# Nine-stage stack of gated FFN and mixer layers with modulated norms

A Trainium2 kernel in raw Bass, and a series of changes to it. Each change is traced through the code, then its result is given.

The kernel runs nine stages over 256 tokens of width 1024, six gated FFNs and three mixers, and streams the weights in numbered units through three `raw` slots filled by the sync queue. For each unit the scalar engine copies `raw` into a float32r high part, the vector engine subtracts that to get a low part, and the tensor engine multiplies with both parts. `load(n)` reuses a slot once `lo_done` shows that unit n-3 has been split. A fourth slot, `raw[:, 3, :]`, carries the modulation units from (0, 8) on in the order of `ada_no`: `load_ada` waits until `ada_used` counts every lower number, and the vector engine's `ada` waits on `raw_full[3]` for its own number. Each engine follows its own queue, and semaphores order the queues against one another.

## The inputs

The reference program's inputs, by name, type and shape:

~~~text
x: float32 [1, 256, 1024]
c: float32 [1, 1024]
ada_w: float32 [2, 1024, 9216]
ada_b: float32 [2, 9216]
norm_g: float32 [2, 3, 1024]
ffn_w_gate: float32 [2, 2, 1024, 2816]
ffn_w_up: float32 [2, 2, 1024, 2816]
ffn_w_down: float32 [2, 2, 2816, 1024]
w_in: float32 [2, 1024, 9728]
conv_w: float32 [2, 3, 1024]
w_conv_out: float32 [2, 1024, 1024]
w_attn_out: float32 [2, 512, 1024]
w_o: float32 [2, 1024, 1024]
rel_bias: float32 [32, 24]
final_g: float32 [1024]
ffn1_pre_g_2: float32 [1, 1024]
ffn1_w1_2: float32 [1, 1024, 2816]
ffn1_w3_2: float32 [1, 1024, 2816]
ffn1_w2_2: float32 [1, 2816, 1024]
ffn1_post_g_2: float32 [1, 1024]
mix_pre_g_2: float32 [1, 1024]
w_in_2: float32 [1, 1024, 3584]
conv_w_2: float32 [1, 4, 1024]
conv_b_2: float32 [1, 1024]
rg_a_w_2: float32 [1, 16, 64, 64]
rg_a_b_2: float32 [1, 1024]
rg_x_w_2: float32 [1, 16, 64, 64]
rg_x_b_2: float32 [1, 1024]
lru_lambda_2: float32 [1, 1024]
w_lru_out_2: float32 [1, 1024, 1024]
attn_sinks_2: float32 [1, 16]
rel_bias_2: float32 [32, 16]
w_attn_out_2: float32 [1, 1024, 1024]
w_gate_2: float32 [1, 1024, 2048]
b_gate_2: float32 [1, 2048]
w_o_2: float32 [1, 1024, 1024]
mix_post_g_2: float32 [1, 1024]
ffn2_pre_g_2: float32 [1, 1024]
ffn2_w1_2: float32 [1, 1024, 2816]
ffn2_w3_2: float32 [1, 1024, 2816]
ffn2_w2_2: float32 [1, 2816, 1024]
ffn2_post_g_2: float32 [1, 1024]
~~~

## The kernel

This version passes the check below. Parts that the changes do not touch are left out, as marked.

~~~python
import math
from contextlib import ExitStack
import concourse.bass as bass
from concourse import mybir
F32 = mybir.dt.float32
F32R = mybir.dt.float32r
ALU = mybir.AluOpType
ACT = mybir.ActivationFunctionType
AX = mybir.AxisListType.X
P = 128
T = 256
D = 1024
KC = D // P
FF = 2816
UC = 256
NG = FF // UC
DEPTH = 2
HD = 64
QKV = 1536
EPS = 1e-6
NEG = -1e30
ADA_UNITS = 3 * D // UC
STAGES = ("ffn", "mix1", "ffn", "ffn", "mix1", "ffn", "ffn", "mix2", "ffn")
UNITS = {"ffn": 3 * NG, "mix1": 48, "mix2": 34}
BASE = [sum(UNITS[k] for k in STAGES[:s]) for s in range(len(STAGES))]
NORMS = len(STAGES)
STEPS = 16
TAIL_AT1, TAIL_AT2 = 30, 14
V_ADA = 0
V_NORM = 72
V_C = 120
V_CONV = 200
V_FINAL = 248
# ... lines 34 to 36 left out
V_BA = 344
V_BX = 352
V_LAM = 360
V_BG = 368
def up_unit(i, kh):
    return kh if i == 0 else 3 * i - 1 + kh
def down_unit(i):
    return 3 * i + 4 if i < NG - 1 else 3 * NG - 1
def is_up(s, k):
    return STAGES[s] == "ffn" and k not in [down_unit(i) for i in range(NG)]
def slot_tables():
    slot, prev, full, last = [], [], [], {}
    raws = [32, 32, 32]
    for s, kind in enumerate(STAGES):
        for k in range(UNITS[kind]):
            n = len(slot)
            if kind == "ffn" and k % 4 == 3 or kind != "ffn" and k == UNITS[kind] - 1:
                c = 3
            else:
                c = min(range(3), key=lambda q: last.get(q, -1))
            slot.append(c)
            prev.append(last.get(c, -1))
            last[c] = n
            raws[n % 3] += 32 if is_up(s, k) else 16
            full.append(raws[n % 3])
    return slot, prev, full
SLOT, PREV, RAW_FULL = slot_tables()
def ada_no(p, u):
    return u - 8 if p == 0 else 4 + (p - 1) * ADA_UNITS + u
def ffn_ada(s):
    if s == 0:
        units, twice = [(0, u) for u in range(8, 12)] + [(1, u) for u in range(12)], (1, 2, 3, 4, 5, 6)
    elif s in (2, 3):
        units, twice = [(s + 1, u) for u in range(12)], (3, 6)
    else:
        return [None] * NG, [None] * NG
    units = iter(units)
    mid, end = [None] * NG, [None] * NG
    for i in range(NG - 1):
        mid[i] = next(units) if i in twice else None
        end[i] = next(units)
    return mid, end
def stat_events():
    ev = [("n", 0, t) for t in range(2)]
    for s in range(NORMS):
        for t in range(2):
            ev += [("f", s, t)] if s == 5 else []
            ev += [("p", s, t)] if s >= 6 else []
            ev += [("n", s + 1, t)] if s < 8 else []
    return {e: i for i, e in enumerate(ev)}
STAT = stat_events()
def x_ready(s, t, h, final=False):
    c = 4 * s + (4 if s > 5 else 0)
    if s == 5:
        return c + 4 * t + (2 if final else 0) + h + 1
    return c + 2 * t + h + 1
def build(nc, a, out):
    ctx = ExitStack()
    with ctx:
        def sb(name, shape, dt=F32, where=None):
            return (where or ctx).enter_context(nc.sbuf_tensor(name, shape, dt))
        def sem(name):
            return ctx.enter_context(nc.semaphore(name))
        scr1 = nc.dram_tensor("bias_lines_1", (24, 384), F32, kind="Internal").ap()
        scr2 = nc.dram_tensor("bias_lines_2", (16, 384), F32, kind="Internal").ap()
# ... lines 102 to 124 left out
        spare = sb("spare", [P, 1])
        rstd = sb("rstd", [P, len(STAT)])
        negm = sb("negm", [P, 4, 2])
        ssum = sb("ssum", [P, 4, 2])
# ... lines 129 to 133 left out
        def hid(v, i):
            return v[:, 2 * (i % 2):2 * (i % 2) + 2, :]
        with ExitStack() as r:
            S = sb("S", [P, 2, 768], F32, r)
            pT = sb("pT", [P, 768], F32, r)
            B = sb("B", [P, 2, 768], F32, r)
            otok = sb("otok", [P, 2, 2, P], F32, r)
        with ExitStack() as r:
            w3 = sb("w3", [P, 2, 2048], F32R, r)
            ones_w = sb("ones_w", [P, P], F32, r)
            rowsq = sb("rowsq", [P, len(STAT), 4], F32, r)
            modt = sb("modt", [P, 16], F32, r)
            nsc = sb("nsc", [P, KC], F32, r)
# ... lines 147 to 186 left out
        def norm_tiles(A):
            return (xn_a, ub_a) if A in (1, 4, 7, 8) else (xn_b, ub_b)
# ... lines 189 to 193 left out
        def parts_of(n):
            c = SLOT[n]
            return (hi[:, c, :], lo[:, c, :]) if c < 3 else (w3[:, 0, :], w3[:, 1, :])
        hs = f3[:, :].rearrange("p (t f) -> p t f", t=2)
        sg = f1[:, :].rearrange("p (t f) -> p t f", t=2)
        PA = ctx.enter_context(nc.psum_tensor("PA", [P, 1024], F32))
        PB = ctx.enter_context(nc.psum_tensor("PB", [P, 1024], F32))
        PC = ctx.enter_context(nc.psum_tensor("PC", [P, 2048], F32))
        prod = [PA[:, 0:512], PA[:, 512:1024], PC[:, 1536:2048]]
        MOD = PB[:, 512:528]
        SC = PC[:, 0:1024]
        PT = PB[:, 0:768]
        OB = PC[:, 1024:1280]
        OT = PC[:, 1280:1536]
        RA = PB[:, 512:1024]
        RX = PC[:, 1536:2048]
        def pair(i):
            return PB if i % 2 else PA
        def turned(i):
            return pair(i)[:, :].rearrange("p (t x) -> p t x", t=2)[:, :, 0:UC].rearrange("p t (f q) -> p t f q", f=2)
        def by_tile(h):
            return h.rearrange("p f (t q) -> p t f q", t=2)
# ... lines 216 to 262 left out
        def tail_banks(tail, wide):
            n, out_ = 0, []
            for kind, j in tail:
                if kind == "ya" and wide:
                    out_.append(PC[:, 0:1024])
                else:
# ... lines 269 to 281 left out
        def width(s):
            return P if s % 2 == 0 else 2 * P
# ... lines 284 to 290 left out
        def _(sp):
            def load(n, *srcs):
                if n >= 3:
                    sp.wait_ge(lo_done, n - 2)
                elif n == 1:
                    sp.wait_ge(ada_p, 3)
                else:
                    sp.wait_ge(ada_d, 3 + n // 2)
                dst = raw[:, n % 3, :].rearrange("p (k f) -> p k f", k=srcs[0].shape[1])
                w = srcs[0].shape[2]
                for g, src in enumerate(srcs):
                    sp.dma_start(dst[:, :, g * w:(g + 1) * w], src).then_inc(raw_full[n % 3], 16)
            def load_ada(unit):
                if unit is None:
                    return
                p, u = unit
                n = ada_no(p, u)
                if n:
                    sp.wait_ge(ada_used, n)
                else:
                    sp.wait_ge(ada_p, 4)
                sp.dma_start(raw[:, 3, :].rearrange("p (k f) -> p k f", k=KC),
                             ada_v[p // 3][:, :, (p % 3) * 3 * D + u * UC:(p % 3) * 3 * D + (u + 1) * UC])\
                    .then_inc(raw_full[3], 16)
            def ffn(s, g_v, u_v, d_v):
                b = BASE[s]
                mid, end = ffn_ada(s)
                def up(i, kh):
                    rows_, c = slice(4 * kh, 4 * kh + 4), slice(i * UC, (i + 1) * UC)
                    load(b + up_unit(i, kh), g_v[:, rows_, c], u_v[:, rows_, c])
                up(0, 0)
                up(0, 1)
                up(1, 0)
                up(1, 1)
                load(b + down_unit(0), d_v[0])
                for i in range(NG):
                    load_ada(mid[i])
                    if i + 2 < NG:
                        up(i + 2, 0)
                        up(i + 2, 1)
                    elif i + 2 == NG:
                        load(b + down_unit(NG - 1), d_v[NG - 1])
                    load_ada(end[i])
                    if i + 2 < NG:
                        load(b + down_unit(i + 1), d_v[i + 1])
            def tail(s, at, units, srcs, wo, ada):
                for n, (kind, j) in enumerate(units):
                    view, c0, w = srcs[kind]
                    load(BASE[s] + at + n, view[:, :, c0 + j * w:c0 + (j + 1) * w])
                    if ada and 2 <= n <= 12 and n % 2 == 0:
                        load_ada((ada, 5 + n // 2))
                for j in range(4):
                    load(BASE[s] + at + len(units) + j, wo[:, 2 * j:2 * j + 2, :])
            def mixer(s, l):
                b = BASE[s]
                for n in range(6):
                    e = n % 2
                    load(b + n, win_v[l][:, 4 * e:4 * e + 4, 2 * QKV + n // 2 * 512:2 * QKV + (n // 2 + 1) * 512])
                load_ada((s + 1, 0))
                for n in range(12):
                    c = n % 2 * QKV + n // 2 * UC
                    if n >= 6 and n % 2 == 0:
                        load_ada((s + 1, n // 2 - 2))
                    load(b + 6 + n, win_v[l][:, :, c:c + UC])
                for n in range(12):
                    if n in (0, 2):
                        load_ada((s + 1, 4 + n // 2))
                    c = 3 * QKV + n % 3 * D + n // 3 * UC
                    load(b + 18 + n, win_v[l][:, :, c:c + UC])
                tail(s, TAIL_AT1, TAIL1,
                     {"ga": (win_v[l], 3 * QKV + 4 * D, UC), "ya": (wao_v[l], 0, 512),
                      "gc": (win_v[l], 3 * QKV + 3 * D, UC), "yc": (wco_v[l], 0, UC)}, wo_v[l], s + 1)
            for u in range(8):
                c = u % 4
                if u >= 4:
                    if c % 2:
                        sp.wait_ge(ada_p, c // 2 + 1)
                    else:
                        sp.wait_ge(ada_d, c // 2 + 1)
                sp.dma_start(raw[:, c, :].rearrange("p (k f) -> p k f", k=KC),
                             ada_v[0][:, :, u * UC:(u + 1) * UC]).then_inc(raw_full[c], 16)
            for l in range(DEPTH):
                ffn(3 * l, wg_v[2 * l], wu_v[2 * l], wd_v[2 * l])
                mixer(3 * l + 1, l)
                ffn(3 * l + 2, wg_v[2 * l + 1], wu_v[2 * l + 1], wd_v[2 * l + 1])
            ffn(6, *[v[0] for v in ffn2_v[0]])
            for n, c in enumerate([5, 0, 1, 2, 3, 4, 6, 10, 7, 11, 8, 12, 9, 13]):
                load(BASE[7] + n, win2_v[0][:, :, c * UC:(c + 1) * UC])
            tail(7, TAIL_AT2, TAIL2,
                 {"ga": (wgate2_v[0], D, UC), "ya": (wao2_v[0], 0, UC), "gc": (wgate2_v[0], 0, UC),
# ... lines 381 to 449 left out
        def _(act):
            A = nc.scalar.activation
            def split(n):
                act.wait_ge(raw_full[n % 3], RAW_FULL[n])
                if PREV[n] >= 0:
                    act.wait_ge(unit_done, PREV[n] + 1)
                A(parts_of(n)[0], raw[:, n % 3, :], ACT.Copy).then_inc(hi_done, 1)
            def after(n):
                act.wait_ge(unit_done, n + 1)
            def row_std(e, source, ready, k):
                E = STAT[e]
# ... lines 461 to 470 left out
            def half_of(t):
                return lambda h: x[:, t, h * 512:(h + 1) * 512]
            def norm_x(Aq, t, ready):
                row_std(("n", Aq, t), half_of(t), ready, 1.0)
            def apply(Aq, t):
                ub = norm_tiles(Aq)[1]
                gain, shift = gains(Aq)
                act.wait_ge(tn_done, 4 * Aq + 2 * t + 1)
                if Aq < 6 and t == 0:
                    act.wait_ge(mods_rdy, Aq + 1)
                if t:
                    act.wait_ge(nl_done, Aq * 8 + 4)
                def evict(c):
                    return A(ub[:, c, :], PC[:, t * D + c * P:t * D + (c + 1) * P], ACT.Identity,
                             scale=gain[:, c:c + 1], bias=(z8 if shift is None else shift)[:, c:c + 1])
                def high(j):
                    if j < 2:
# ... lines 488 to 499 left out
                high(3)
            def change(s, between, behind):
                Aq = s + 1
                for t in range(2):
                    if s == 5:
                        row_std(("f", s, t), half_of(t), lambda h: act.wait_ge(x_done, x_ready(s, t, h)), 1.0)
                    if s >= 6:
                        row_std(("p", s, t), lambda h: PC[:, t * D + h * 512:t * D + (h + 1) * 512],
                                lambda h: d_ready(act, s, t, h), 1.0 if s == 7 else 4.0)
                    if s < 8:
                        norm_x(Aq, t, lambda h: act.wait_ge(x_done, x_ready(s, t, h, True)))
                        if t == 0:
                            between()
                        apply(Aq, t)
                if s < 8:
                    behind()
            def ffn(s, fo):
                b = BASE[s]
                def silu(i, t):
                    if t:
                        after(b + up_unit(i, 1))
                    else:
                        act.wait_ge(gu0_done, fo * NG + i + 1)
                    A(sg[:, t, :], pair(i)[:, t * 512:t * 512 + UC], ACT.Silu).then_inc(sil_done, 1)
                def hidden(i):
                    act.wait_ge(hT_done, (fo * NG + i) * 2 + 2)
                    if i > 1:
                        after(b + down_unit(i - 2))
                    A(by_tile(hid(cH, i)), turned(i), ACT.Copy).then_inc(hH_done, 2)
                def hidden_tile(i, t):
                    act.wait_ge(hT_done, (fo * NG + i) * 2 + t + 1)
                    A(by_tile(hid(cH, i))[:, t], turned(i)[:, t], ACT.Copy).then_inc(hH_done, 1)
                split(b + 3)
                silu(0, 0)
                silu(0, 1)
                split(b + 4)
                for i in range(1, NG):
                    split(b + 3 * i + 2)
                    hidden(i - 1)
                    if i < NG - 1:
                        split(b + 3 * i + 3)
                        silu(i, 0)
                        silu(i, 1)
                        split(b + 3 * i + 4)
                if s < 8:
                    split(b + 33)
                silu(NG - 1, 0)
                silu(NG - 1, 1)
                A(spare[:, :], eps[:, 0:1], ACT.Sqrt)
                hidden_tile(NG - 1, 0)
                if s < 8:
                    split(b + 34)
                hidden_tile(NG - 1, 1)
# ... lines 553 to 573 left out
            def chunk_T(n, c, oH):
                act.wait_ge(ot_done, n + 1)
                A(oH[:, c, :], OT, ACT.Copy).then_inc(oh_done, 1)
            def tail(s, at, units, banks, to_gate, gbias, mH, m32, n0, per_chunk):
                b = BASE[s] + at
                for n, (kind, j) in enumerate(units):
                    if n == 0:
                        per_chunk()
                    after(b + n)
                    if kind in ("ga", "gc"):
                        dst = to_gate(kind, j)
                        if gbias is None:
                            A(dst[:, :], banks[n], ACT.Sigmoid).then_inc(sg_done, 1)
                        else:
                            for m in range(2):
                                c = gbias + (KC if kind == "ga" else 0) + 2 * j + m
                                i = A(dst[:, m * T:(m + 1) * T], banks[n][:, m * T:(m + 1) * T],
                                      ACT.Sigmoid, bias=vec[:, c:c + 1])
                            i.then_inc(sg_done, 1)
                    elif kind == "yc":
                        act.wait_ge(m32_done, n0 + j + 1)
                        A(mH[:, 2 * j:2 * j + 2, :].rearrange("p c t -> p (c t)"), m32[:, :], ACT.Copy)\
                            .then_inc(mH_done, 1)
                    split(b + n + 3)
                A(spare[:, :], eps[:, 0:1], ACT.Sqrt)
                split(b + len(units) + 3)
            def mixer_behind(s):
                def behind():
                    A(spare[:, :], eps[:, 0:1], ACT.Silu)
                    split(BASE[s] + 2)
# ... lines 604 to 633 left out
            for t in range(2):
                norm_x(0, t, lambda h: act.wait_ge(x_in, 16))
            split(0)
            apply(0, 0)
# ... lines 638 to 664 left out
                def last_chunk():
                    chunk_T(l * 4 + 3, 3, oH1)
                    conv_high(3)
# ... lines 668 to 689 left out
            def wo_between(s):
                def between():
                    split(BASE[s + 1])
                    split(BASE[s + 1] + 1)
                return between
            def nothing():
                pass
            for l in range(DEPTH):
                s = 3 * l
                ffn(s, 2 * l)
                change(s, nothing, lambda: split(BASE[s + 1] + 2))
                mixer(s + 1, l)
                change(s + 1, wo_between(s + 1), mixer_behind(s + 2))
                ffn(s + 2, 2 * l + 1)
                change(s + 2, nothing, mixer_behind(s + 3))
            ffn(6, 4)
            change(6, nothing, lambda: split(BASE[7] + 2))
            b = BASE[7]
            for n in range(6):
                after(b + n)
                if n == 5:
                    A(k2[:, :, :].rearrange("p c t -> p (c t)"), prod[2], ACT.Copy).then_inc(cv_act, 1)
                elif n:
                    A(q2[:, 2 * n - 2:2 * n, :].rearrange("p c t -> p (c t)"), prod[n % 3], ACT.Copy,
                      scale=HD ** -0.5)
                split(b + n + 3)
            def lru(j, stage):
                if stage == 0:
                    act.wait_ge(lru_v, 6 * j + 1)
                    A(lt, lw, ACT.Tanh, scale=-1.0)
                    A(ra, lw, ACT.Exp).then_inc(lru_a, 1)
                elif stage == 1:
                    act.wait_ge(lru_v, 6 * j + 3)
                    A(lt, lw, ACT.Sqrt).then_inc(lru_a, 1)
# ... lines 724 to 726 left out
            for t in range(STEPS):
                j, i = divmod(t, 4)
                n = 6 + 2 * j
                if j and i in (0, 2):
                    chunk_T(8 + t // 2 - 2, t // 2 - 2, oH2)
                tick(2, 32, 0, t, STEPS)
                if j and i < 3:
                    lru(j - 1, i)
                if i == 1:
# ... lines 736 to 753 left out
            def last_chunks():
# ... lines 755 to 760 left out
                lru(3, 2)
            tail(7, TAIL_AT2, TAIL2, BANK2, lambda kind, j: f1 if kind == "ga" else f2, V_BG,
                 mH2, m322, 8, last_chunks)
            change(7, wo_between(7), mixer_behind(8))
            ffn(8, 5)
            change(8, nothing, nothing)
        @block.vector
        def _(dve):
            V = nc.vector
            def split(n):
                dve.wait_ge(hi_done, n + 1)
                h, l = parts_of(n)
                V.tensor_tensor(l, raw[:, n % 3, :], h.bitcast(F32), ALU.subtract).then_inc(lo_done, 1)
            def after(n):
                dve.wait_ge(unit_done, n + 1)
            def ada_unit(col, slot, full, done):
# ... lines 777 to 783 left out
                i.then_inc(done, 1)
            def ada(unit):
                if unit is not None:
                    ada_unit(unit[1] * UC, 3, (ada_no(*unit) + 3) * 16, ada_used)
            def mods(p):
# ... lines 789 to 795 left out
                dve.drain()
            def gates_in(p):
                dve.wait_ge(gate_mm, p + 1)
                dve.wait_ge(gb_full, (p + 1) * 16)
                V.tensor_tensor(gate_b[:, 0:512], PB[:, 0:512], gate_b[:, 0:512], ALU.add)
                V.tensor_tensor(gate_b[:, 512:1024], PB[:, 512:1024], gate_b[:, 512:1024], ALU.add)\
                    .then_inc(gate_rdy, 1)
            def recip(e):
                E = STAT[e]
# ... lines 805 to 816 left out
            def apply(Aq, t):
# ... lines 818 to 820 left out
                for c in range(4, KC):
                    src = PC[:, t * D + c * P:t * D + (c + 1) * P]
                    if shift is None:
                        i = V.tensor_scalar(ub[:, c, :], src, gain[:, c:c + 1], None, ALU.mult)
                    else:
# ... lines 826 to 834 left out
            def add_gated(s, t):
                for h in range(2):
                    xh = x[:, t, h * 512:(h + 1) * 512]
                    d_ready(dve, s, t, h)
                    dve.drain()
                    V.tensor_tensor(f1[:, :], PC[:, t * D + h * 512:t * D + (h + 1) * 512],
                                    gate_b[:, h * 512:(h + 1) * 512], ALU.mult)
                    dve.drain()
                    V.scalar_tensor_tensor(xh, f1[:, :], 1.0 if STAGES[s] == "mix1" else 0.5, xh,
                                           ALU.mult, ALU.add).then_inc(x_done, 1)
            def final_norm(t):
                rs = recip(("f", 5, t))
                if t == 0:
                    dve.wait_ge(fin_full, 16)
                for h in range(2):
                    xh = x[:, t, h * 512:(h + 1) * 512]
                    V.scalar_tensor_tensor(xh, xh, rs, final_b[:, h * 512:(h + 1) * 512], ALU.mult, ALU.mult)\
                        .then_inc(x_done, 1)
            def add_postnorm(s, t):
                rs = recip(("p", s, t))
                if t == 0:
                    dve.wait_ge(gb_full, (s + 1) * 16)
                for h in range(2):
                    xh = x[:, t, h * 512:(h + 1) * 512]
                    d_ready(dve, s, t, h)
                    dve.drain()
                    V.scalar_tensor_tensor(f1[:, :], PC[:, t * D + h * 512:t * D + (h + 1) * 512], rs,
                                           gate_b[:, h * 512:(h + 1) * 512], ALU.mult, ALU.mult)
                    dve.drain()
                    V.tensor_tensor(xh, xh, f1[:, :], ALU.add).then_inc(x_done, 1)
            def change(s, early, between, behind):
                Aq = s + 1
                for t in range(2):
                    if t == 0:
                        early()
                    if s < 6:
                        add_gated(s, t)
                    else:
                        add_postnorm(s, t)
                    if s == 5:
                        final_norm(t)
                    if s < 8:
                        normed(Aq, t)
                        if t == 0:
                            between()
                            if Aq < 6:
                                mods(Aq)
                        apply(Aq, t)
                if s < 8:
                    behind()
            def ffn(s, fo, first=None):
                b = BASE[s]
                mid, end = ffn_ada(s)
                def mult(i, t):
                    dve.wait_ge(sil_done, (fo * NG + i) * 2 + t + 1)
                    V.tensor_tensor(hs[:, t, :], pair(i)[:, t * 512 + UC:(t + 1) * 512], sg[:, t, :], ALU.mult)\
                        .then_inc(h32_done, 1)
                def low(i):
                    dve.wait_ge(hH_done, (fo * NG + i) * 2 + 2)
                    V.tensor_tensor(by_tile(hid(cL, i)), turned(i), by_tile(hid(cH, i)).bitcast(F32), ALU.subtract)\
                        .then_inc(hL_done, 2)
                def low_tile(i, t):
                    dve.wait_ge(hH_done, (fo * NG + i) * 2 + t + 1)
                    V.tensor_tensor(by_tile(hid(cL, i))[:, t], turned(i)[:, t], by_tile(hid(cH, i))[:, t].bitcast(F32),
                                    ALU.subtract).then_inc(hL_done, 1)
                split(b + 3)
                if first is not None:
                    first()
                mult(0, 0)
                mult(0, 1)
                split(b + 4)
                ada(end[0])
                for i in range(1, NG - 1):
                    split(b + 3 * i + 2)
                    low(i - 1)
                    split(b + 3 * i + 3)
                    ada(mid[i])
                    mult(i, 0)
                    mult(i, 1)
                    if i == 6 and s < 6:
                        gates_in(s)
                    split(b + 3 * i + 4)
                    ada(end[i])
                split(b + 32)
                low(NG - 2)
                if s < 8:
                    split(b + 33)
                mult(NG - 1, 0)
                mult(NG - 1, 1)
                low_tile(NG - 1, 0)
                return lambda: low_tile(NG - 1, 1)
            def tick(blk, st0, s0, k, buse, n=4):
                if k < n:
                    s = s0 + k
                    pr, w = len(parts(blk, s)), width(s)
                    h = s // 2
                    dve.wait_ge(sc_done, st0 + s + 1)
                    if s % 2 == 0:
# ... lines 933 to 935 left out
                    L = S[:, s % 2, 0:pr * w].rearrange("p (g n) -> p g n", g=pr)
                    b = B[:, h % 2, 0:pr * 256].rearrange("p (g n) -> p g n", g=pr)
                    if blk == 2 and s % 2 == 0:
                        V.memset(b[0:64, :, 0:64], NEG)
                        V.memset(b[64:128, :, 192:256], NEG)
# ... lines 941 to 979 left out
            def chunk_T(n, c, oH, oL):
                dve.wait_ge(oh_done, n + 1)
                V.tensor_tensor(oL[:, c, :], OT, oH[:, c, :].bitcast(F32), ALU.subtract)\
                    .then_inc(ol_done, 1)
            def tail(s, at, units, banks, to_gate, mH, mL, m32, ya, wide, n0, sg0, per_chunk, ada_):
                sgn = sg0
                b = BASE[s] + at
                for n, (kind, j) in enumerate(units):
                    if ada_ is not None and n <= 10 and n % 2 == 0:
                        ada((ada_, 6 + n // 2))
                    if n == 0:
                        per_chunk()
                    after(b + n)
                    if kind in ("ga", "gc"):
                        sgn = sgn + 1
                    elif kind == "ya":
                        dve.wait_ge(sg_done, sgn)
                        if wide:
                            for e in range(2):
                                V.tensor_tensor(ya[:, e * 512:(e + 1) * 512], banks[n][:, e * 512:(e + 1) * 512],
                                                to_gate("ga", e)[:, :], ALU.mult)
                        else:
                            V.tensor_tensor(ya[:, :], banks[n], to_gate("ga", j)[:, :], ALU.mult)
                    else:
                        dve.wait_ge(sg_done, sgn)
                        V.tensor_tensor(m32[:, :], banks[n], to_gate("gc", j)[:, :], ALU.mult)
                        dve.drain()
                        e = (j % 2) if wide else 0
                        V.tensor_tensor(m32[:, :], m32[:, :], ya[:, e * 512:(e + 1) * 512], ALU.add)\
                            .then_inc(m32_done, 1)
                        dve.wait_ge(mH_done, n0 + j + 1)
                        V.tensor_tensor(mL[:, 2 * j:2 * j + 2, :].rearrange("p c t -> p (c t)"), m32[:, :],
                                        mH[:, 2 * j:2 * j + 2, :].rearrange("p c t -> p (c t)").bitcast(F32),
                                        ALU.subtract).then_inc(mL_done, 1)
                        dve.wait_ge(mL_done, n0 + j + 1)
                    split(b + n + 3)
                split(b + len(units) + 3)
            dve.wait_ge(rowsT, 1)
            V.tensor_copy(vec[:, :], PA[:, 0:384]).then_inc(vec_done, 1)
# ... lines 1019 to 1042 left out
                V.tensor_scalar(lamk[:, 5, :], lamk[:, 4, :], -1.0, None, ALU.add)
                dve.drain()
                V.tensor_tensor(lamk[:, 5, :], lamk[:, 1, :], lamk[:, 5, :], ALU.subtract)
                V.reciprocal(lamk[:, 0, :], lamk[:, 4, :])
                dve.drain()
                V.tensor_tensor(lamk[:, 5, :], lamk[:, 5, :], lamk[:, 0, :], ALU.mult)
                V.tensor_tensor(lamk[:, 2, :], lamk[:, 2, :], lamk[:, 3, :], ALU.add)
                dve.drain()
                V.tensor_tensor(lamk[:, 2, :], lamk[:, 2, :], lamk[:, 5, :], ALU.add)
                dve.drain()
                V.tensor_scalar(lamk[:, 0, :], lamk[:, 2, :], -8.0, None, ALU.mult)
                dve.drain()
            def mixer(s, l):
                b = BASE[s]
                V.tensor_copy(cwl[:, :], vec[:, l * 24 + V_CONV:l * 24 + V_CONV + 24])
                for n in range(6):
                    split(b + n + 3)
                for r in range(6):
                    if r == 3:
                        gates_in(s)
                    split(b + 9 + 2 * r)
                    split(b + 10 + 2 * r)
                    ada((s + 1, r))
                st0 = l * STEPS
                def conv(j, taps):
                    for tap in taps:
                        if tap == 0:
                            for m in range(2):
                                V.tensor_scalar(f3[:, m * T:(m + 1) * T], cpad[:, m, 2:2 + T],
                                                cwl[:, 2 * j + m:2 * j + m + 1], None, ALU.mult)
                            continue
                        dve.drain()
                        for m in range(2):
                            V.scalar_tensor_tensor(f3[:, m * T:(m + 1) * T], cpad[:, m, 2 + tap:2 + tap + T],
                                                   cwl[:, tap * 8 + 2 * j + m:tap * 8 + 2 * j + m + 1],
                                                   f3[:, m * T:(m + 1) * T], ALU.mult, ALU.add)
                    if taps[-1] == 2:
                        dve.drain()
                        V.tensor_tensor(f3[:, :], f3[:, :], f1[:, :], ALU.mult).then_inc(c32_done, 1)
# ... lines 1082 to 1104 left out
                    split(c + 4)
                    tick(1, st0, 4 * j, 4, l * 4)
                    after(c + 2)
                    dve.wait_ge(cv_act, (l * 4 + j + 1) * 2)
                    V.tensor_tensor(cpad[:, :, 4:], prod[2].rearrange("p (c t) -> p c t", c=2),
                                    f2[:, :].rearrange("p (c t) -> p c t", c=2), ALU.mult)
                    tick(1, st0, 4 * j, 5, l * 4)
                    split(c + 5)
                gates = {0: f1, 1: f2, 2: f1, 3: f2}
                tail(s, TAIL_AT1, TAIL1, BANK1, lambda kind, j: gates[j] if kind == "ga" else f3,
                     mH1, mL1, m321, ya1, True, l * 4, l * 8, last_chunk, s + 1)
            def nothing():
                pass
            def ffn_change(s, late, behind):
                if s < 6:
                    def between():
                        late()
                        split(BASE[s + 1] + 1)
                    change(s, nothing, between, behind)
                elif s < 8:
                    def early():
                        late()
                        split(BASE[s + 1] + 1)
                    change(s, early, nothing, behind)
                else:
                    change(s, late, nothing, nothing)
            def wo_change(s, behind):
                def between():
                    split(BASE[s + 1])
                    split(BASE[s + 1] + 1)
                change(s, nothing, between, behind)
            for l in range(DEPTH):
                s = 3 * l
                ffn_change(s, ffn(s, 2 * l, small_terms if l == 0 else None), lambda: split(BASE[s + 1] + 2))
                mixer(s + 1, l)
                wo_change(s + 1, lambda: split(BASE[s + 2] + 2))
                ffn_change(s + 2, ffn(s + 2, 2 * l + 1), lambda: split(BASE[s + 3] + 2))
            ffn_change(6, ffn(6, 4), lambda: split(BASE[7] + 2))
            b = BASE[7]
            for n in range(6):
                if n == 0:
                    after(b)
                    V.tensor_copy(v2[:, :, :], prod[0].rearrange("p (t f) -> p t f", t=2))
                if n == 5:
                    dve.wait_ge(cv_act, 4 * 2 * 2 + 1)
                    V.tensor_copy(k2s[0:64, :, :], k2[64:128, :, :])
                    V.tensor_copy(k2s[64:128, :, :], k2[0:64, :, :])
                split(b + n + 3)
            def lru(j, stage):
                if stage == 0:
# ... lines 1155 to 1159 left out
                    V.tensor_tensor(ig, ig, xc, ALU.mult).then_inc(lru_v, 1)
                elif stage == 1:
                    dve.wait_ge(lru_a, 3 * j + 2)
                    V.tensor_tensor(lw, ra, ra, ALU.mult)
# ... lines 1164 to 1194 left out
            for t in range(STEPS):
                j, i = divmod(t, 4)
                n = 6 + 2 * j
                if j and i in (0, 2):
                    chunk_T(8 + t // 2 - 2, t // 2 - 2, oH2, oL2)
                tick(2, 32, 0, t, 8, STEPS)
                if j and i < 3:
                    lru(j - 1, i)
                if i == 1:
# ... lines 1204 to 1209 left out
            def last_chunks():
# ... lines 1211 to 1216 left out
                lru(3, 2)
            tail(7, TAIL_AT2, TAIL2, BANK2, lambda kind, j: f1 if kind == "ga" else f2,
                 mH2, mL2, m322, ya2, False, 8, 16, last_chunks, None)
            wo_change(7, lambda: split(BASE[8] + 2))
            ffn_change(8, ffn(8, 5), nothing)
        @block.tensor
        def _(pe):
            MM = nc.tensor.matmul
            def arrive(n):
                pe.wait_ge(lo_done, n + 1)
            def mm3(o, n, c0, w, xh, xl, first, last):
                wh, wl = parts_of(n)
                MM(o, wh[:, c0:c0 + w], xl, start=first, stop=False, skip_group_check=True)
                MM(o, wl[:, c0:c0 + w], xh, start=False, stop=False, skip_group_check=True)
                return MM(o, wh[:, c0:c0 + w], xh, start=False, stop=last, skip_group_check=True)
            def tok3(o, n, c0, w, xh, xl, first, last):
                wh, wl = parts_of(n)
                MM(o, xl, wh[:, c0:c0 + w], start=first, stop=False, skip_group_check=True)
                MM(o, xh, wl[:, c0:c0 + w], start=False, stop=False, skip_group_check=True)
                return MM(o, xh, wh[:, c0:c0 + w], start=False, stop=last, skip_group_check=True)
            def need(Aq, t, k):
                pe.wait_ge(nl_done, Aq * 8 + t * 4 + k // 2 + 1)
            def tile_of(v, k, t):
                return v[:, k, t * P:(t + 1) * P]
# ... lines 1241 to 1245 left out
            def unit(n, o, xh, xl, nk=KC, cw=UC):
# ... lines 1247 to 1249 left out
                i.then_inc(unit_done, 1)
            def wide(n, o, kh, t, first, last, Aq=None, mid=None):
                arrive(n)
                for e in range(2):
                    for kk in (0, 1) if e == 0 else (2, 3):
                        k = 4 * kh + kk
                        if Aq is not None:
                            need(Aq, t, k)
                        i = tok3(o, n, kk * 512, 512, tile_of(nh, k, t), tile_of(nl, k, t),
                                 first and kk == 0, last and kk == 3)
                    if e == 0 and mid is not None:
                        mid()
                return i
            def mods(p):
# ... lines 1264 to 1267 left out
                for c in range(16):
                    if p or c // 2 % 2 == 0:
                        i = MM(MOD[:, c:c + 1], acc[:, c * P:(c + 1) * P], ones[:, 0:1], start=True, stop=True)
                i.then_inc(mod_done, 1)
# ... lines 1272 to 1286 left out
            def ffn(s, fo):
                b = BASE[s]
                def up(i, kh, t, Aq=None, mid=None):
                    n = b + up_unit(i, kh)
                    m = wide(n, pair(i)[:, t * 512:(t + 1) * 512], kh, t, kh == 0, kh == 1, Aq, mid)
                    if t:
                        m.then_inc(unit_done, 1)
                    elif kh:
                        m.then_inc(gu0_done, 1)
                def turn_h(i, t):
# ... lines 1297 to 1300 left out
                def down(i, t, h):
                    n = b + down_unit(i)
                    arrive(n)
                    pe.wait_ge(hL_done, (fo * NG + i) * 2 + (t + 1 if i == NG - 1 else 2))
# ... lines 1305 to 1384 left out
            def chunk_T(n, ring, o_need):
# ... lines 1386 to 1390 left out
                i.then_inc(ot_done, 1)
            def tail(s, at, units, banks, oH, oL, wide_, first_unit, nka, taken):
                for n, (kind, j) in enumerate(units):
                    k = BASE[s] + at + n
                    if n == 0:
                        first_unit(k, banks[n])
                    elif kind in ("ga", "gc"):
                        unit(k, banks[n], nh, nl)
                    elif kind == "ya":
                        pe.wait_ge(ol_done, taken)
                        unit(k, banks[n], oH, oL, nk=nka, cw=512 if wide_ else UC)
                    else:
                        unit(k, banks[n], cH, cL)
# ... lines 1404 to 1452 left out
            def mixer(s, l):
                b = BASE[s]
                def value(n, t, Aq=None, mid=None):
                    m = wide(b + n, pair(1 - n // 2 % 2)[:, t * 512:(t + 1) * 512], n % 2, t, n % 2 == 0, n % 2 == 1,
                             Aq, mid)
                    if t:
                        m.then_inc(unit_done, 1)
                value(0, 0, s)
                value(1, 0, s, lambda: turn_x(s, 1))
                value(0, 1, s)
                value(1, 1, s)
                for n in range(2, 6):
                    if n == 4:
                        pe.wait_ge(v_done, l * 3 + 1)
                    value(n, 0)
                    value(n, 1)
                for n in range(12):
                    if n == 0:
                        pe.wait_ge(v_done, l * 3 + 2)
                    unit(b + 6 + n, prod[n % 3], nh, nl)
                    if n == 5:
                        pe.wait_ge(v_done, l * 3 + 3)
                        gate_sums(s)
                st0 = l * STEPS
                pe.wait_ge(gate_rdy, s + 1)
                for j in range(4):
                    c = b + 18 + 3 * j
                    if j == 0:
                        arrive(c + 2)
                    for u in range(3):
                        arrive(c + u)
                        half(c + u, prod[u], 0, nh, nl)
                        if u == 0 and j:
                            chunk_T(l * 4 + j - 1 if j > 1 else None, (j - 1) % 2, st0 + 4 * j)
                        tick(1, st0, 4 * j, 2 * u, v1, l * 4 + j if j else None)
                        half(c + u, prod[u], 1, nh, nl).then_inc(unit_done, 1)
                        tick(1, st0, 4 * j, 2 * u + 1, v1)
                def first_unit(k, o):
                    unit(k, o, nh, nl)
                    chunk_T(l * 4 + 3, 1, st0 + 16)
                tail(s, TAIL_AT1, TAIL1, BANK1, oH1, oL1, True, first_unit, 4, l * 4 + 4)
                out_proj(s, mH1, mL1, l * 4)
# ... lines 1495 to 1552 left out
    def bucket1(dist):
        d = np.maximum(dist, 1).astype(np.float32)
        large = 16 + (np.log(d / 16) / np.log(2048 / 16) * 16).astype(np.int32)
        return np.where(dist < 16, dist, np.minimum(large, 31))
# ... lines 1557 to 1570 left out
def kernel(**inputs):
# ... lines 1572 to 1577 left out
    for name, value in [*inputs.items(), ("onehot_1", one1), ("onehot_2", one2)]:
        v = np.ascontiguousarray(value)
        arrays[f"in_{name}"] = v
        args[name] = nc.dram_tensor(f"in_{name}", v.shape, F32, kind="ExternalInput").ap()
    out = nc.dram_tensor("out_y", (T, D), F32, kind="ExternalOutput").ap()
# ... lines 1583 to 1586 left out
~~~

## The check

Each version is built for the chip and then run in the instruction-level simulator with its race detector on. The run must end, and the outputs must be finite and agree with the reference within bounds. A version can fail by a data race (a PSUM bank conflict among them), a semaphore race, a deadlock, NaN or inf, wrong values, a read of memory that it has not written, or a refusal by the build. The simulator fills memory that was never written with NaN and refuses most reads of bytes that still belong to an earlier tile.

## Change 1, to the kernel above

This one passes the check and is taken as given; some later changes start from it.

~~~diff
--- before.py
+++ after.py
@@ -64,18 +64,21 @@
 def ada_no(p, u):
     return u - 8 if p == 0 else 4 + (p - 1) * ADA_UNITS + u
 def ffn_ada(s):
-    if s == 0:
-        units, twice = [(0, u) for u in range(8, 12)] + [(1, u) for u in range(12)], (1, 2, 3, 4, 5, 6)
-    elif s in (2, 3):
-        units, twice = [(s + 1, u) for u in range(12)], (3, 6)
-    else:
+    phases = {0: (0, 8, 1, 8), 2: (3, 0, 3, 9), 3: (3, 9, 4, 8)}
+    if s not in phases:
         return [None] * NG, [None] * NG
+    p0, u0, p1, u1 = phases[s]
+    units = [(p0, u) for u in range(u0, 12 if p1 > p0 else u1)] + [(p1, u) for u in range(u1 if p1 > p0 else 0)]
+    twice = (4, 6, 8)[:len(units) - 9]
     units = iter(units)
     mid, end = [None] * NG, [None] * NG
-    for i in range(NG - 1):
-        mid[i] = next(units) if i in twice else None
-        end[i] = next(units)
+    for i in range(1, NG - 1):
+        mid[i] = next(units)
+        end[i] = next(units) if i in twice else None
     return mid, end
+MIX_ADA = (1, 3, 5, 6, 8, 10, 11, 13, 15, 17)
+def mix_ada(s):
+    return [(s, u) for u in range(8, 12)] + [(s + 1, u) for u in range(6)]
 def stat_events():
     ev = [("n", 0, t) for t in range(2)]
     for s in range(NORMS):
@@ -323,16 +326,14 @@
                 up(1, 0)
                 up(1, 1)
                 load(b + down_unit(0), d_v[0])
-                for i in range(NG):
-                    load_ada(mid[i])
-                    if i + 2 < NG:
-                        up(i + 2, 0)
-                        up(i + 2, 1)
-                    elif i + 2 == NG:
-                        load(b + down_unit(NG - 1), d_v[NG - 1])
-                    load_ada(end[i])
-                    if i + 2 < NG:
-                        load(b + down_unit(i + 1), d_v[i + 1])
+                for i in range(NG - 2):
+                    up(i + 2, 0)
+                    load_ada(end[i] or mid[i + 1])
+                    up(i + 2, 1)
+                    load(b + down_unit(i + 1), d_v[i + 1])
+                    if end[i]:
+                        load_ada(mid[i + 1])
+                load(b + down_unit(NG - 1), d_v[NG - 1])
             def tail(s, at, units, srcs, wo, ada):
                 for n, (kind, j) in enumerate(units):
                     view, c0, w = srcs[kind]
@@ -346,17 +347,18 @@
                 for n in range(6):
                     e = n % 2
                     load(b + n, win_v[l][:, 4 * e:4 * e + 4, 2 * QKV + n // 2 * 512:2 * QKV + (n // 2 + 1) * 512])
-                load_ada((s + 1, 0))
+                    if n == 3:
+                        load_ada(mix_ada(s)[0])
                 for n in range(12):
                     c = n % 2 * QKV + n // 2 * UC
-                    if n >= 6 and n % 2 == 0:
-                        load_ada((s + 1, n // 2 - 2))
                     load(b + 6 + n, win_v[l][:, :, c:c + UC])
+                    if n in MIX_ADA:
+                        load_ada(mix_ada(s)[MIX_ADA.index(n) + 1])
                 for n in range(12):
-                    if n in (0, 2):
-                        load_ada((s + 1, 4 + n // 2))
                     c = 3 * QKV + n % 3 * D + n // 3 * UC
                     load(b + 18 + n, win_v[l][:, :, c:c + UC])
+                    if n + 12 in MIX_ADA[:-1]:
+                        load_ada(mix_ada(s)[MIX_ADA.index(n + 12) + 1])
                 tail(s, TAIL_AT1, TAIL1,
                      {"ga": (win_v[l], 3 * QKV + 4 * D, UC), "ya": (wao_v[l], 0, 512),
                       "gc": (win_v[l], 3 * QKV + 3 * D, UC), "yc": (wco_v[l], 0, UC)}, wo_v[l], s + 1)
@@ -862,7 +864,7 @@
                                            gate_b[:, h * 512:(h + 1) * 512], ALU.mult, ALU.mult)
                     dve.drain()
                     V.tensor_tensor(xh, xh, f1[:, :], ALU.add).then_inc(x_done, 1)
-            def change(s, early, between, behind):
+            def change(s, early, midway, between, behind):
                 Aq = s + 1
                 for t in range(2):
                     if t == 0:
@@ -871,6 +873,8 @@
                         add_gated(s, t)
                     else:
                         add_postnorm(s, t)
+                    if t == 0:
+                        midway()
                     if s == 5:
                         final_norm(t)
                     if s < 8:
@@ -903,12 +907,11 @@
                 mult(0, 0)
                 mult(0, 1)
                 split(b + 4)
-                ada(end[0])
                 for i in range(1, NG - 1):
+                    ada(mid[i])
                     split(b + 3 * i + 2)
                     low(i - 1)
                     split(b + 3 * i + 3)
-                    ada(mid[i])
                     mult(i, 0)
                     mult(i, 1)
                     if i == 6 and s < 6:
@@ -1055,14 +1058,12 @@
             def mixer(s, l):
                 b = BASE[s]
                 V.tensor_copy(cwl[:, :], vec[:, l * 24 + V_CONV:l * 24 + V_CONV + 24])
-                for n in range(6):
+                for n in range(18):
+                    if n == 12:
+                        gates_in(s)
                     split(b + n + 3)
-                for r in range(6):
-                    if r == 3:
-                        gates_in(s)
-                    split(b + 9 + 2 * r)
-                    split(b + 10 + 2 * r)
-                    ada((s + 1, r))
+                    if n in MIX_ADA:
+                        ada(mix_ada(s)[MIX_ADA.index(n)])
                 st0 = l * STEPS
                 def conv(j, taps):
                     for tap in taps:
@@ -1117,22 +1118,19 @@
                 pass
             def ffn_change(s, late, behind):
                 if s < 6:
-                    def between():
-                        late()
-                        split(BASE[s + 1] + 1)
-                    change(s, nothing, between, behind)
+                    change(s, nothing, late, lambda: split(BASE[s + 1] + 1), behind)
                 elif s < 8:
                     def early():
+                        split(BASE[s + 1] + 1)
                         late()
-                        split(BASE[s + 1] + 1)
-                    change(s, early, nothing, behind)
+                    change(s, early, nothing, nothing, behind)
                 else:
-                    change(s, late, nothing, nothing)
+                    change(s, late, nothing, nothing, nothing)
             def wo_change(s, behind):
                 def between():
                     split(BASE[s + 1])
                     split(BASE[s + 1] + 1)
-                change(s, nothing, between, behind)
+                change(s, nothing, nothing, between, behind)
             for l in range(DEPTH):
                 s = 3 * l
                 ffn_change(s, ffn(s, 2 * l, small_terms if l == 0 else None), lambda: split(BASE[s + 1] + 2))
~~~

## Change 2, on top of change 1

~~~diff
--- before.py
+++ after.py
@@ -326,14 +326,16 @@
                 up(1, 0)
                 up(1, 1)
                 load(b + down_unit(0), d_v[0])
-                for i in range(NG - 2):
-                    up(i + 2, 0)
-                    load_ada(end[i] or mid[i + 1])
-                    up(i + 2, 1)
-                    load(b + down_unit(i + 1), d_v[i + 1])
-                    if end[i]:
-                        load_ada(mid[i + 1])
-                load(b + down_unit(NG - 1), d_v[NG - 1])
+                for i in range(NG):
+                    load_ada(mid[i])
+                    if i + 2 < NG:
+                        up(i + 2, 0)
+                        up(i + 2, 1)
+                    elif i + 2 == NG:
+                        load(b + down_unit(NG - 1), d_v[NG - 1])
+                    load_ada(end[i])
+                    if i + 2 < NG:
+                        load(b + down_unit(i + 1), d_v[i + 1])
             def tail(s, at, units, srcs, wo, ada):
                 for n, (kind, j) in enumerate(units):
                     view, c0, w = srcs[kind]
@@ -916,8 +918,8 @@
                     mult(i, 1)
                     if i == 6 and s < 6:
                         gates_in(s)
+                    ada(end[i])
                     split(b + 3 * i + 4)
-                    ada(end[i])
                 split(b + 32)
                 low(NG - 2)
                 if s < 8:
~~~

The change places the `load_ada` calls of the sync queue's `ffn` before and after each pair of `up` loads, and moves `ada(end[i])` ahead of `split(b + 3 * i + 4)`. Two things are to be checked: whether `load_ada(mid[i])` is issued without waiting on a split that follows `ada(mid[i])`, and whether `end[i]` reaches `raw[:, 3, :]` without needing that later split.

Counting from `b`, sync pass i-1 ends with the load of `down_unit(i)`, unit 3i+4, which needs split 3i+1. `load_ada(mid[i])` is the next call. On the vector queue split 3i+1 closes pass i-1 (for i = 1 it is `split(b + 4)` ahead of the loop), and `ada(mid[i])` heads pass i. The lower numbers, `mid[i - 1]` and any `end[i - 1]`, are used before that split. The load of `mid[i]` therefore waits on nothing behind its consumer.

Behind `mid[i]` the sync queue loads units 3i+5 and 3i+6, which need splits 3i+2 and 3i+3, and then `end[i]`, numbered one above `mid[i]`. The vector queue runs `ada(mid[i])`, those two splits, `ada(end[i])`, and then split 3i+4.

In pass 4 of stage 0 the numbers are 3 and 4, the splits are 14 and 15, and split 16 takes a unit loaded in pass 3. The one load that needs split 16 is unit 19, placed behind `load_ada(end[i])`. Both ada loads reach `raw[:, 3, :]` and the queues advance.

Verdict: it passes the check.

Result: the version passed the check.

## Change 3, to the kernel above

~~~diff
--- before.py
+++ after.py
@@ -64,18 +64,11 @@
 def ada_no(p, u):
     return u - 8 if p == 0 else 4 + (p - 1) * ADA_UNITS + u
 def ffn_ada(s):
-    if s == 0:
-        units, twice = [(0, u) for u in range(8, 12)] + [(1, u) for u in range(12)], (1, 2, 3, 4, 5, 6)
-    elif s in (2, 3):
-        units, twice = [(s + 1, u) for u in range(12)], (3, 6)
-    else:
-        return [None] * NG, [None] * NG
-    units = iter(units)
-    mid, end = [None] * NG, [None] * NG
-    for i in range(NG - 1):
-        mid[i] = next(units) if i in twice else None
-        end[i] = next(units)
-    return mid, end
+    units = [(0, u) for u in range(8, 12)] if s == 0 else []
+    if s in (0, 2, 3):
+        units += [(s + 1, u) for u in range(12 if s == 2 else 8)]
+    units += [None] * (12 - len(units))
+    return [None] + units[:9] + [None], [None] * 4 + units[9:10] + [None] + units[10:11] + [None] + units[11:] + [None] * 2
 def stat_events():
     ev = [("n", 0, t) for t in range(2)]
     for s in range(NORMS):
@@ -346,15 +339,16 @@
                 for n in range(6):
                     e = n % 2
                     load(b + n, win_v[l][:, 4 * e:4 * e + 4, 2 * QKV + n // 2 * 512:2 * QKV + (n // 2 + 1) * 512])
-                load_ada((s + 1, 0))
+                    if n >= 2:
+                        load_ada((s, 6 + n))
                 for n in range(12):
                     c = n % 2 * QKV + n // 2 * UC
                     if n >= 6 and n % 2 == 0:
-                        load_ada((s + 1, n // 2 - 2))
+                        load_ada((s + 1, n // 2 - 3))
                     load(b + 6 + n, win_v[l][:, :, c:c + UC])
                 for n in range(12):
-                    if n in (0, 2):
-                        load_ada((s + 1, 4 + n // 2))
+                    if n in (0, 2, 4):
+                        load_ada((s + 1, 3 + n // 2))
                     c = 3 * QKV + n % 3 * D + n // 3 * UC
                     load(b + 18 + n, win_v[l][:, :, c:c + UC])
                 tail(s, TAIL_AT1, TAIL1,
@@ -862,7 +856,7 @@
                                            gate_b[:, h * 512:(h + 1) * 512], ALU.mult, ALU.mult)
                     dve.drain()
                     V.tensor_tensor(xh, xh, f1[:, :], ALU.add).then_inc(x_done, 1)
-            def change(s, early, between, behind):
+            def change(s, early, midway, between, behind):
                 Aq = s + 1
                 for t in range(2):
                     if t == 0:
@@ -871,6 +865,8 @@
                         add_gated(s, t)
                     else:
                         add_postnorm(s, t)
+                    if t == 0:
+                        midway()
                     if s == 5:
                         final_norm(t)
                     if s < 8:
@@ -903,12 +899,11 @@
                 mult(0, 0)
                 mult(0, 1)
                 split(b + 4)
-                ada(end[0])
                 for i in range(1, NG - 1):
+                    ada(mid[i])
                     split(b + 3 * i + 2)
                     low(i - 1)
                     split(b + 3 * i + 3)
-                    ada(mid[i])
                     mult(i, 0)
                     mult(i, 1)
                     if i == 6 and s < 6:
@@ -1057,6 +1052,8 @@
                 V.tensor_copy(cwl[:, :], vec[:, l * 24 + V_CONV:l * 24 + V_CONV + 24])
                 for n in range(6):
                     split(b + n + 3)
+                    if n >= 2:
+                        ada((s, 6 + n))
                 for r in range(6):
                     if r == 3:
                         gates_in(s)
@@ -1117,22 +1114,19 @@
                 pass
             def ffn_change(s, late, behind):
                 if s < 6:
-                    def between():
-                        late()
-                        split(BASE[s + 1] + 1)
-                    change(s, nothing, between, behind)
+                    change(s, nothing, late, lambda: split(BASE[s + 1] + 1), behind)
                 elif s < 8:
                     def early():
+                        split(BASE[s + 1] + 1)
                         late()
-                        split(BASE[s + 1] + 1)
-                    change(s, early, nothing, behind)
+                    change(s, early, nothing, nothing, behind)
                 else:
-                    change(s, late, nothing, nothing)
+                    change(s, late, nothing, nothing, nothing)
             def wo_change(s, behind):
                 def between():
                     split(BASE[s + 1])
                     split(BASE[s + 1] + 1)
-                change(s, nothing, between, behind)
+                change(s, nothing, nothing, between, behind)
             for l in range(DEPTH):
                 s = 3 * l
                 ffn_change(s, ffn(s, 2 * l, small_terms if l == 0 else None), lambda: split(BASE[s + 1] + 2))
~~~

The change gives `ffn_ada` new `mid` and `end` lists, moves units 8 to 11 into the mixer, and for `s < 6` calls `late()` earlier in `ffn_change`. Two things are to be checked: whether `mid` and `end`, read in issue order, follow the numbering of `ada_no` that `ada_used` counts, and whether the mixer's `load_ada((s, 6 + n))` waits only on splits whose `raw` loads are already issued.

For stage 0 `units` holds (0, 8) to (0, 11) and (1, 0) to (1, 7), numbers 0 to 11 in `ada_no`. The return line puts `units[:9]` into `mid[1]` to `mid[9]` and `units[9:10]` into `end[4]`. The sync loop calls `load_ada(mid[i])`, then `load_ada(end[i])`, so number 9 follows number 3 and waits for `ada_used` of 9.

Vector passes 1 to 4 use numbers 0 to 3, which leaves `ada_used` at 4. At the end of pass 4 `ada(end[4])` waits for `raw_full[3]` of (9 + 3) * 16 = 192, while two preloads and four units have given 96. The sync queue stands at that very load. Numbers 4 to 8 are `mid[5]` to `mid[9]`, behind `ada(end[4])` on the vector queue and behind the blocked load on the sync queue. Neither queue can move.

The mixer holds a second fault: `load_ada((s, 6 + n))` at n = 3 needs (s, 8) used, which follows `split(b + 5)`, and unit 5 is loaded behind it. Stage 0 runs before any mixer, so the numbering is met first.

Verdict: it deadlocks.

Result: the version deadlocked.

~~~text
DeadlockException: Deadlock detected!
simulate(): machine quiescent with 18 timeline(s) still parked — deadlock:
  Core 0: DVE waits for SP, SP waits for DVE.
  Core 0: DVE is stuck at I-3897 (TensorScalarPtr, kernel.py:774): raw_full3 (Sem103) is 96 and must be >= 192. SP I-125 (DMACopy, kernel.py:305) would add 16, but SP is stuck at it; 59 more instructions would add to it.
  Core 0: SP is stuck at I-125 (DMACopy, kernel.py:305): ada_used (Sem106) is 4 and must be >= 9. DVE I-3911 (TensorScalarPtr, kernel.py:777) would add 1, but comes 14 instructions after I-3897, where DVE is stuck; 59 more instructions would add to it.
  Core 0: PL is stuck at I-1011 (DMACopy, kernel.py:405): x_done (Sem118) is 0 and must be >= 4. DVE I-4104 (Tenso
~~~

## Change 4, on top of change 1

~~~diff
--- before.py
+++ after.py
@@ -916,8 +916,8 @@
                     mult(i, 1)
                     if i == 6 and s < 6:
                         gates_in(s)
+                    ada(end[i])
                     split(b + 3 * i + 4)
-                    ada(end[i])
                 split(b + 32)
                 low(NG - 2)
                 if s < 8:
@@ -1058,12 +1058,16 @@
             def mixer(s, l):
                 b = BASE[s]
                 V.tensor_copy(cwl[:, :], vec[:, l * 24 + V_CONV:l * 24 + V_CONV + 24])
-                for n in range(18):
-                    if n == 12:
+                for n in range(6):
+                    split(b + n + 3)
+                    if n >= 2:
+                        ada((s, 6 + n))
+                for r in range(6):
+                    if r == 3:
                         gates_in(s)
-                    split(b + n + 3)
-                    if n in MIX_ADA:
-                        ada(mix_ada(s)[MIX_ADA.index(n)])
+                    split(b + 9 + 2 * r)
+                    split(b + 10 + 2 * r)
+                    ada((s + 1, r))
                 st0 = l * STEPS
                 def conv(j, taps):
                     for tap in taps:
~~~

The change moves `ada(end[i])` ahead of `split(b + 3 * i + 4)` and regroups the vector mixer's `split` and `ada` calls, leaving the sync queue's order as it is. Two things are to be checked: whether the load of `end[i]` can be issued before that split, and whether each mixer `load_ada` placed by `MIX_ADA` waits only on `ada_used` counts the vector engine can already reach.

Counting from `b`, sync pass i loads unit 3i+5, which needs split 3i+2. For i of 4, 6 and 8 `load_ada(end[i] or mid[i + 1])` then takes `end[i]` where it is set, which needs `ada(mid[i])` done. Vector pass i runs `ada(mid[i])`, splits 3i+2 and 3i+3, then `ada(end[i])`. Unit 3i+7, the load that needs split 3i+4, stands behind the ada load, so `end[i]` arrives without that split.

In the mixer (s, 8) is loaded behind unit 3, and (s, 9) to (s, 11) behind units 7, 9 and 11, which need splits 4, 6 and 8. The vector engine uses these four after splits 5, 6, 7 and 8. The load of (s, 9) waits for the use after split 5, and unit 5 is issued ahead of unit 7.

Units (s + 1, 0) to (s + 1, 5) are loaded behind units 12, 14, 16, 17, 19 and 21. Those need splits 9, 11, 13, 14, 16 and 18 and the previous use, after splits 8, 10, 12, 14, 16 and 18. Unit (s + 1, r) is used after split 10+2r, which is later each time, and its raw units are issued.

Verdict: it passes the check.

Result: the version passed the check.
